# One DiT layer: modulated norms, two FFNs, convolution, attention and context

A Trainium2 kernel in Tile, and a series of changes to it. Each change is traced through the code, then its result is given.

The kernel runs one transformer layer over 1024 latent and 256 context tokens, with every large product split into high and low float32r parts and summed from three matmuls in PSUM. The class `Winograd` computes two 512-token chunks with seven products per pair of weight columns: `lefts` loads and combines the weights, `norm0` and `norm1` build the operands `r`, and `start` or `start_together` computes the first two products of some pairs early. SBUF activations share 38 `A` slots, weights share three `raw`, four `wh` and four `wl` slots, temporaries share eleven `t` slots, and PSUM is divided into five `s`, two `t` and one `o` bank. The opening interleaves modulation, token transposes and the first products through generators stepped by `run`. Tile orders reads and writes and hands out slots; while `strict[0]` is true, every instruction is marked by `keep_in_program_order`, and the instructions of each engine also keep their written order.

## The inputs

The reference program's inputs, by name, type and shape:

~~~text
x: float32 [1, 1024, 1024]
c: float32 [1, 1024]
ctx: float32 [1, 256, 1024]
c_ctx: float32 [1024]
w_mod: float32 [1, 1024, 9216]
b_mod: float32 [1, 9216]
norm1_g: float32 [1, 1024]
norm2_g: float32 [1, 1024]
norm3_g: float32 [1, 1024]
ffn1_w_in: float32 [1, 1024, 5632]
ffn1_w_out: float32 [1, 2816, 1024]
w_in: float32 [1, 1024, 6656]
conv_w: float32 [1, 3, 1024]
q_norm_g: float32 [1, 128]
k_norm_g: float32 [1, 128]
w_branch_conv: float32 [1, 1024, 1024]
w_branch_attn: float32 [1, 1024, 1024]
w_out: float32 [1, 1024, 1024]
ffn2_w_in: float32 [1, 1024, 5632]
ffn2_w_out: float32 [1, 2816, 1024]
final_g: float32 [1024]
~~~

## The kernel

This version passes the check below. Parts that the changes do not touch are left out, as marked.

~~~python
import math
from contextlib import ExitStack
import concourse.bass as bass
import concourse.tile as tile
from concourse import mybir
from concourse._compat import with_exitstack
from concourse.masks import make_identity
F32 = mybir.dt.float32
F32R = mybir.dt.float32r
I32 = mybir.dt.int32
AF = mybir.ActivationFunctionType
ALU = mybir.AluOpType
AX = mybir.AxisListType
PSUM = bass.MemoryType.PSUM
DRAM = bass.MemoryType.DRAM
P = 128
D = 1024
KD = D // P
L = 1024
CT = 256
FF = 2816
NH = FF // P
HD = 128
NQ = 8
NKV = 2
EPS = 1e-6
SCALE = HD ** -0.5
D_IN = 6656
O_BG, O_CG, O_VC, O_Q, O_K, O_V, O_GC, O_GA = 0, 1024, 2048, 3072, 4096, 4352, 4608, 5632
C0, C1, CC = ("l", 0, 512), ("l", 512, 512), ("c", 0, CT)
A_BUFS = 38
W_BUFS = 4
AHEAD = 2
SIDE_FROM = 6
STEPS = (0, 12, 12, 12, 10, 8, 14)
WAIT = 4
RESIDENT, AH2, AH3 = 2, 5, 6
SLOT = 1024
@with_exitstack
def tile_dit_layer(
    ctx: ExitStack,
    tc: tile.TileContext,
    x: bass.AP,
    c: bass.AP,
    ctxt: bass.AP,
    c_ctx: bass.AP,
    w_mod: bass.AP,
    b_mod: bass.AP,
    norm1_g: bass.AP,
    norm2_g: bass.AP,
    norm3_g: bass.AP,
    ffn1_w_in: bass.AP,
    ffn1_w_out: bass.AP,
    w_in: bass.AP,
# ... lines 55 to 59 left out
    w_out: bass.AP,
    ffn2_w_in: bass.AP,
    ffn2_w_out: bass.AP,
    final_g: bass.AP,
    rope: bass.AP,
    out: bass.AP,
):
    nc = tc.nc
    strict = [False]
    class Engine:
        def __init__(self, engine):
            self.engine = engine
        def __getattr__(self, name):
            def issue(*args, **kw):
                inst = getattr(self.engine, name)(*args, **kw)
                if strict[0]:
                    tc.keep_in_program_order(inst)
                return inst
            return issue
    act, dve, pool, pe, sp = (Engine(e) for e in (nc.scalar, nc.vector, nc.gpsimd, nc.tensor, nc.sync))
    const = ctx.enter_context(tc.tile_pool(name="const", bufs=1))
    apool = ctx.enter_context(tc.tile_pool(name="apool", bufs=A_BUFS))
    wpool = ctx.enter_context(tc.tile_pool(name="wpool", bufs=5))
    tpool = ctx.enter_context(tc.tile_pool(name="tpool", bufs=11))
    spool = ctx.enter_context(tc.tile_pool(name="spool", bufs=4))
    psum = ctx.enter_context(tc.tile_pool(name="psum", bufs=4, space=PSUM))
    dram = ctx.enter_context(tc.tile_pool(name="dram", bufs=1, space=DRAM))
    n_tiles = [0]
    def uniq(s):
        n_tiles[0] += 1
        return f"{s}_{n_tiles[0]}"
    def atile(name, shape=(P, SLOT), dt=F32):
        return apool.tile(list(shape), dt, tag="A", name=uniq(name))
    def ttile(name, n=512, dt=F32):
        t = tpool.tile([P, 512], dt, tag="t", name=uniq(name))
        return t[:, :n]
    def small(name, n, dt=F32):
        return spool.tile([P, n], dt, tag=f"s{n}_{name}", name=uniq(name))
    def ps_s(n=512):
        return psum.tile([P, 512], F32, tag="s", name=uniq("ps"), bufs=5)[:, :n]
    def ps_t(n=512):
        return psum.tile([P, 512], F32, tag="t", name=uniq("pt"), bufs=2)[:, :n]
    def ps_o(n=512):
        return psum.tile([P, 512], F32, tag="o", name=uniq("po"), bufs=1)[:, :n]
    def matmul(out, w, x, start, stop, pinned=False):
        inst = pe.matmul(out, w, x, start=start, stop=stop)
        if pinned:
            tc.keep_in_program_order(inst)
    def transpose(out, in_, pinned=False):
        n = in_.shape[0]
        inst = pe.transpose(out, in_, ident[:n, :n])
        if pinned:
            tc.keep_in_program_order(inst)
    def load(out, in_, pinned=False):
        inst = sp.dma_start(out=out, in_=in_)
        if pinned:
            tc.keep_in_program_order(inst)
    ident = const.tile([P, P], F32, name="ident")
    make_identity(nc, ident[:])
    ones = const.tile([P, 1], F32, name="ones")
    dve.memset(ones[:], 1.0)
    ones_r = const.tile([P, 1], F32R, name="ones_r")
    act.copy(out=ones_r[:], in_=ones[:])
    cols = const.tile([P, P], F32, name="cols")
    bcol = const.tile([P, 72], F32, name="bcol")
    voff, n_vec = {}, [0]
    def load_vectors(group, rows):
        raw = ttile("vraw", P)
        r0 = 0
        for name, v in rows:
            n = v.shape[0] // P
            load(out=raw[r0 : r0 + n, :], in_=v.rearrange("(a b) -> a b", b=P))
            voff[name] = n_vec[0] + r0
            r0 += n
        pv = ps_t(r0)
        transpose(pv, raw[:r0, :])
        dst = bcol[:] if group == "b" else cols[:, n_vec[0] : n_vec[0] + r0]
        dve.tensor_copy(out=dst, in_=pv)
        n_vec[0] += r0 if group != "b" else 0
    load_vectors(0, [("c", c[0]), ("cc", c_ctx), ("g1", norm1_g[0])])
    def col(name, k=0):
        o = voff[name] + k
        return cols[:, o : o + 1]
    silu_c = const.tile([P, 16], F32, name="silu_c")
    act.activation(out=silu_c[:], in_=cols[:, :16], func=AF.Silu)
    modl = const.tile([P, 72], F32, name="modl")
    modc = const.tile([P, 40], F32, name="modc")
    def split(src, hi, lo, lo_eng=None, hi_eng=None):
        if hi_eng is dve:
            dve.tensor_copy(out=hi, in_=src)
        else:
            act.copy(out=hi, in_=src)
        (lo_eng or dve).tensor_sub(out=lo, in0=src, in1=hi.bitcast(F32))
    def load_parts(name, src, pinned=False):
        t = atile(name, (P, 2, 512), F32R)
        raw = t[:, 1].bitcast(F32)
        load(raw, src, pinned)
        split(raw, t[:, 0], t[:, 1])
        return t
    def load_w(src, shape, lo_eng=None, pinned=False):
        raw = wpool.tile([P, SLOT], F32, tag="raw", name=uniq("raw"), bufs=3)
        hi = wpool.tile([P, SLOT], F32R, tag="wh", name=uniq("wh"), bufs=W_BUFS)
        lo = wpool.tile([P, SLOT], F32R, tag="wl", name=uniq("wl"), bufs=W_BUFS)
# ... lines 163 to 168 left out
    def load_cols(w, o, lo_eng=None, pinned=False):
        return load_w(w[:, o : o + P].rearrange("(k p) n -> p k n", p=P), (KD, P), lo_eng, pinned)
    def mm3(ps, terms, k0=0, k1=None):
        last = len(terms) - 1
        for i, (wh, wl, xh, xl) in list(enumerate(terms))[k0:k1]:
            matmul(ps, wh, xh, start=(i == 0), stop=False)
            matmul(ps, wh, xl, start=False, stop=False)
            matmul(ps, wl, xh, start=False, stop=(i == last))
# ... lines 177 to 200 left out
    def bcast(y, n):
        pr = ps_t(n)
        for j in range(n // P):
            transpose(pr[:, j * P : (j + 1) * P], y[:, j : j + 1].to_broadcast([P, P]), pinned=True)
        return pr
    def later_mod(m, halves=(0, 1), streams=None):
        if streams is None:
            streams = (0, 1) if m < 5 else (0,)
        for half in halves:
# ... lines 210 to 246 left out
            yield
    def fetch_mod(m, half):
        raws = []
        for kk in range(KD // 2):
            raw = atile("rawm", (P, 2, 512))
            o = m * D + half * 512
            load(out=raw[:], in_=w_mod[0, kk * 256 : (kk + 1) * 256, o : o + 512].rearrange("(a p) n -> p a n", p=P))
            raws.append(raw)
        return raws
    def column_adds(m, half, pm, streams):
        c0 = m * 8 + half * 4
        for i, v in enumerate(streams):
            dve.tensor_add(
                out=(modl, modc)[v][:, c0 : c0 + 4], in0=pm.rearrange("p (k v) -> p v k", v=len(streams))[:, i],
                in1=bcol[:, c0 : c0 + 4],
            )
    def first_mod(m, half, raws):
        sc = silu_c[:].rearrange("p (v k) -> p k v", k=KD)
        pr = ps_s()
# ... lines 266 to 276 left out
        yield
    def second_mod(m, half, raws):
        acc = ttile("macc")
        for k in range(KD):
            raw, s = raws[k // 2][:, k % 2], silu_c[:, k : k + 1]
            if k:
                dve.scalar_tensor_tensor(out=acc, in0=raw, scalar=s, in1=acc, op0=ALU.mult, op1=ALU.add)
            else:
                dve.tensor_scalar(out=acc, in0=raw, scalar1=s, scalar2=None, op0=ALU.mult)
            yield
        ah, al = ttile("acch", dt=F32R), ttile("accl", dt=F32R)
        split(acc, ah, al)
        yield
        pr = ps_s()
        matmul(pr[:1], ones_r[:], ah, start=True, stop=False)
        matmul(pr[:1], ones_r[:], al, start=False, stop=True)
        row = ttile("mrow")
        act.copy(out=row[:1], in_=pr[:1])
        yield
        pm = ps_t(4)
        for j in range(4):
            transpose(pm[:, j : j + 1], row[:1, j * P : (j + 1) * P])
        column_adds(m, half, pm, (0,))
        yield
    def norm_gain(name, m, gname):
        g = {}
        for s in "l" if m >= 5 else "lc":
            g[s] = const.tile([P, 8], F32, name=f"{name}_{s}")
            part_gain(g[s], m, gname, s, 0, 8)
        return g
    def part_gain(t, m, gname, s, a, b):
        mod, c0, o = (modl if s == "l" else modc), (m + 1) * 8, voff[gname]
        dve.tensor_scalar(
            out=t[:, a:b], in0=mod[:, c0 + a : c0 + b], scalar1=1.0, scalar2=math.sqrt(D), op0=ALU.add, op1=ALU.mult
        )
        dve.tensor_mul(out=t[:, a:b], in0=t[:, a:b], in1=cols[:, o + a : o + b])
    def half_gate(name, m):
        g = {}
        for s, mod in (("l", modl), ("c", modc)):
            if s == "c" and m >= 5:
                continue
            t = const.tile([P, 8], F32, name=f"{name}_{s}")
            dve.tensor_scalar(out=t[:], in0=mod[:, m * 8 : (m + 1) * 8], scalar1=0.5, scalar2=None, op0=ALU.mult)
            g[s] = t
        return g
    class Latents:
        def __init__(self, name):
            self.name, self.t = name, {}
        def pair(self, k, i):
            if (k, i) not in self.t:
                self.t[k, i] = atile(self.name, (P, 2, 512))
            return self.t[k, i]
        def __call__(self, k, ch):
            s, o, n = ch
            a = o % 512
            return self.pair(k % 4, o // 512)[:, k // 4, a : a + n]
    class Context:
        def __init__(self, name, dt=F32):
            self.t = [atile(name, (P, 4, CT), dt) for _ in range(2)]
        def __call__(self, k, ch=CC):
            return self.t[k // 4][:, k % 4]
    def sum_squares(xs, ch):
        n = ch[2]
        acc, acc2 = ttile("sq_acc", n), ttile("sq_acc2", n)
# ... lines 341 to 347 left out
        return acc
    def modulated_norm(xs, hh, hl, ch, gain, mod, m):
        s, o, n = ch
        acc = sum_squares(xs, ch)
# ... lines 352 to 367 left out
    def run(steps, n=None):
        if n is None:
            for _ in steps:
                pass
        else:
            for _ in range(n):
                next(steps, None)
    def out_pieces(w, js, spare=False):
        ws = {}
        for j in js:
            t = atile("raw") if spare else wpool.tile([P, SLOT], F32, tag="raw", name=uniq("raw"), bufs=3)
            load(t[:], w[j * P : (j + 1) * P, :])
            for half in range(2):
                wt = wpool.tile([P, 2, 512], F32R, tag="wh", name=uniq("wo"), bufs=W_BUFS)
# ... lines 382 to 384 left out
    class Winograd:
        def __init__(self, xs, gain, mod, m, pairs, plain=False, ahead=3, side_from=None):
            self.xs, self.gain, self.mod, self.m, self.plain = xs, gain, mod, m, plain
            self.r = {i: [None] * 4 for i in range(8)}
            self.side_from = side_from
            self.n_ahead, self.side, self.started, self.n_left = ahead, None, [], 0
            self.source, self.ready = self.lefts(pairs, side_from), []
        def keep(self, i, k, src, lo_eng=None):
            t = atile(f"r{i}", (P, 2, 512), F32R)
            split(src, t[:, 0], t[:, 1], lo_eng)
            self.r[i][k] = t
        def modulated(self, out, k, ch, pr):
            dve.tensor_mul(out=out, in0=self.xs(k, ch), in1=pr)
            self.shifted(out, k)
        def shifted(self, out, k):
            act.activation(
                out=out, in_=out, func=AF.Identity, scale=self.gain[:, k : k + 1],
                bias=self.mod[:, self.m * 8 + k : self.m * 8 + k + 1],
            )
        def norm0(self, in_place=False):
            acc = sum_squares(self.xs, C0)
            yield
            y = rstd_cols([acc], 512, D)
            yield
            pr = bcast(y, 512)
            self.h0 = [self.xs.pair(k, 0) if in_place else atile("h0", (P, 2, 512)) for k in range(4)]
            for i in range(2):
                for k in range(4):
                    h = self.h0[k][:, i]
                    self.modulated(h, k + 4 * i, C0, pr)
                    self.keep(1 + i, k, h, pool if i else None)
                yield
        def square(self, d):
# ... lines 418 to 423 left out
            elif d:
                dve.tensor_add(out=self.acc[0], in0=self.acc[0], in1=sq)
        def norm1(self):
            y = rstd_cols(self.acc, 512, D)
            yield
            pr = bcast(y, 512)
            yield
            t12, t22 = {}, {}
            def scaled(k):
                t22[k] = ttile("h22")
                if self.plain:
                    self.r[0][k] = atile("h12", (P, 2, 512))
                    t12[k] = self.r[0][k][:, 0]
                else:
                    t12[k] = ttile("h12")
                for t, i in ((t12[k], k), (t22[k], k + 4)):
                    dve.tensor_mul(out=t, in0=self.xs(i, C1), in1=pr)
                    self.shifted(t, i)
            scaled(0)
            for k in range(4):
                f, b12, b22 = self.h0[k], t12[k], t22[k]
                t1, t2, t3 = ttile("nt"), ttile("nt"), ttile("nt")
                pool.tensor_sub(out=t1, in0=b12, in1=f[:, 0])
                self.keep(3, k, b22)
                dve.tensor_sub(out=t3, in0=b22, in1=b12)
                if k < 3:
                    scaled(k + 1)
                dve.tensor_sub(out=t2, in0=b22, in1=t1)
                self.keep(7, k, t3)
                self.keep(5, k, t1, pool)
                self.keep(6, k, t2)
                dve.tensor_sub(out=t2, in0=t2, in1=f[:, 1])
                self.keep(4, k, t2, pool)
                yield
        def part_second(self, k):
            t = self.r[0][k]
            h = atile("r0", (P, 2, 512), F32R)
            split(t[:, 0], h[:, 0], h[:, 1])
            self.r[0][k] = h
        def parts(self, k, ch):
            t = self.r[(1, 2, 0, 3)[2 * (ch == C1) + k // 4]][k % 4]
            return t[:, 0], t[:, 1]
        def lefts(self, pairs, side_from):
            def cols(src):
                t = wpool.tile([P, SLOT], F32, tag="raw", name=uniq("raw"), bufs=3)
                load(t[:].rearrange("p (k n) -> p k n", n=P), src.rearrange("(k p) n -> p k n", p=P))
                return t[:, :512], t[:, 512:]
            def parts(src):
                tag = "wh" if self.side_from and 4 <= self.n_left < 8 else "wl"
                self.n_left += 1
                t = wpool.tile([P, 2, 512], F32R, tag=tag, name=uniq(tag), bufs=W_BUFS)
                split(src, t[:, 0], t[:, 1], self.lo_eng)
                return t
            n = self.n_ahead
            for a, _ in pairs[:n]:
                yield from map(parts, cols(a))
            for j, (wa, wb) in enumerate(pairs):
                side = side_from is not None and j >= side_from
                a, b = cols(wa), cols(wb)
                s1, s2, s3 = ttile("s1"), ttile("s2"), ttile("s3")
                pool.tensor_add(out=s1, in0=b[0], in1=b[1])
                pool.tensor_sub(out=s2, in0=s1, in1=a[0])
                pool.tensor_sub(out=s3, in0=a[0], in1=b[0])
                if j >= n:
                    yield from map(parts, a)
                yield parts(s2)
                yield parts(s3)
                if side:
                    yield parts(b[0])
                yield parts(b[1])
                yield parts(s1)
                pool.tensor_sub(out=s2, in0=a[1], in1=s2)
                yield parts(s2)
                if side_from is not None and j == side_from - 1:
                    for wa, wb in pairs[:side_from]:
                        yield from map(parts, cols(wa) + cols(wb))
        def prefetch(self, n, lo_engines=(None, None)):
            while len(self.ready) < n:
                self.lo_eng = lo_engines[len(self.ready) % 2]
                w = next(self.source, None)
                if w is None:
                    break
                self.ready.append(w)
        def left(self):
            self.prefetch(4)
            return self.ready.pop(0)
        def terms(self, ps, w, i, k):
            r = self.r[i][k]
            wh, wl = (w[:, v, k * P : (k + 1) * P] for v in range(2))
            matmul(ps, wh, r[:, 0], start=k == 0, stop=False)
            matmul(ps, wh, r[:, 1], start=False, stop=False)
            matmul(ps, wl, r[:, 0], start=False, stop=k == 3)
        def product(self, i):
            w, ps = self.left(), ps_s()
            for k in range(4):
                self.terms(ps, w, i, k)
            if self.side:
                self.side(i, w)
            return ps
        def first(self):
            u, c = ttile("u"), ttile("c")
            act.copy(out=u, in_=self.product(1))
            dve.tensor_add(out=c, in0=u, in1=self.product(2))
            return u, c
        def start(self, norm):
            for i in range(self.n_ahead):
                t = wpool.tile([P, 2, 512], F32, tag="wh", name=uniq("uc"), bufs=W_BUFS)
                u, c = t[:, 0], t[:, 1]
                act.copy(out=u, in_=self.product(1))
                run(norm, 1)
                dve.tensor_add(out=c, in0=u, in1=self.product(2))
                if i < RESIDENT:
                    self.started.append((u, c))
                else:
                    ucd = dram.tile([P, 2, 512], F32, name=uniq("ucd"))
                    sp.dma_start(out=ucd[:], in_=t[:])
                    self.started.append(ucd)
            run(norm)
        def start_together(self):
            n = self.n_ahead
            ws = [self.ready.pop(0) for _ in range(2 * n)]
            uc = [atile("uc", (P, 2, 512)) for _ in range(n)]
            ps = [ps_s() for _ in range(n)]
            def together(i, js, ps):
                for k in range(4):
                    for j in js:
                        self.terms(ps[j], ws[2 * j + i - 1], i, k)
            for js in ((0, 1), (2, 3)):
                together(1, js, ps)
                yield
                for j in js:
                    act.copy(out=uc[j][:, 0], in_=ps[j])
                yield
            for js in ((0, 1), (2, 3)):
                p2 = {j: ps_s() for j in js}
                together(2, js, p2)
                yield
                for j in js:
                    dve.tensor_add(out=uc[j][:, 1], in0=uc[j][:, 0], in1=p2[j])
                    self.started.append((uc[j][:, 0], uc[j][:, 1]))
                yield
        def fetch(self):
            if self.started and not isinstance(self.started[0], tuple):
                u, c = ttile("u"), ttile("c")
                for i, t in enumerate((u, c)):
                    load(t, self.started[0][:, i])
                self.started[0] = u, c
        def next_first(self):
            if not self.started:
                return self.first()
            self.fetch()
            uc = self.started.pop(0)
            self.fetch()
            return uc
        def second(self, u):
            v, b = ttile("v"), ttile("b")
            dve.tensor_add(out=u, in0=u, in1=self.product(6))
            dve.tensor_add(out=v, in0=u, in1=self.product(7))
            if self.side:
                self.side(0, self.left())
            dve.tensor_sub(out=b, in0=v, in1=self.product(4))
            return v, b
        def third(self, u, v):
            p5 = self.product(5)
            dve.tensor_add(out=v, in0=v, in1=p5)
            dve.tensor_add(out=u, in0=u, in1=p5)
            dve.tensor_add(out=u, in0=u, in1=self.product(3))
            return u, v
        def ffn(self, w_o, gate, last_chunks, after):
            def hidden(a, b, j, ch):
                if j % 2 == 0:
                    t = atile("hid", (P, 2, 512), F32R)
                    g = t[:, 0], t[:, 1]
                else:
                    g = ttile("gh", dt=F32R), ttile("gl", dt=F32R)
                act.activation(out=a, in_=a, func=AF.Silu)
                dve.tensor_mul(out=a, in0=a, in1=b)
                split(a, *g)
                hid[j, ch] = g
            for pr in range(NH // 2):
                hid = {}
                js = (2 * pr, 2 * pr + 1)
                if pr == 0:
                    self.start(self.norm1())
                for j in js:
                    u, c = self.next_first()
                    v, b = self.second(u)
                    hidden(c, b, j, C0)
                    hidden(*self.third(u, v), j, C1)
                ws = out_pieces(w_o, js)
                if pr < NH // 2 - 1:
                    self.prefetch(3)
                for ch in (C0, C1) if pr < NH // 2 - 1 else last_chunks:
                    s, o, n = ch
                    full = (C0, C1)[o // 512]
                    a = o - full[1]
                    for dt in range(KD):
                        po = ps_s(n)
                        c = (dt % 4) * P
                        terms = []
                        for j in (2 * pr, 2 * pr + 1):
                            wt = ws[j, dt // 4]
                            gh, gl = hid[j, full]
                            terms.append((wt[:, 0, c : c + P], wt[:, 1, c : c + P], gh[:, a : a + n], gl[:, a : a + n]))
                        mm3(po, terms)
                        dve.scalar_tensor_tensor(
                            out=xs(dt, ch), in0=po, scalar=gate[:, dt : dt + 1], in1=xs(dt, ch),
                            op0=ALU.mult, op1=ALU.add,
                        )
                        if pr == NH // 2 - 1:
                            after(ch, dt)
    xs, xc = Latents("x"), Context("xc")
    def fetch_tokens(ch):
        s, o, n = ch
        src = x[0] if s == "l" else ctxt[0]
        toks = []
        for j in range(n // P):
            t = atile("xtok")
            load(out=t[:], in_=src[o + j * P : o + (j + 1) * P, :])
            toks.append(t)
        return toks
    def turn_tokens(ch, toks, engines=("dve", "act")):
        s, o, n = ch
        for k in range(KD):
            pt = (ps_o if k % 2 else ps_t)(n)
            for j, t in enumerate(toks):
                transpose(pt[:, j * P : (j + 1) * P], t[:, k * P : (k + 1) * P])
            dst = (xc if s == "c" else xs)(k, ch)
            if engines[k % 2] == "act":
                act.copy(out=dst, in_=pt)
            else:
                dve.tensor_copy(out=dst, in_=pt)
            yield
    strict[0] = False
    load_vectors("b", [("b", b_mod[0])])
    raws10 = fetch_mod(1, 0)
    t0 = fetch_tokens(C0)
    raws00 = fetch_mod(0, 0)
    mod10, mod00 = first_mod(1, 0, raws10), first_mod(0, 0, raws00)
    def column_pairs(w, offsets):
        return [tuple(w[:, o : o + P] for o in ab) for ab in offsets]
    ffn_offsets = [(j * P, FF + j * P) for j in range(NH)]
    gain1 = {s: const.tile([P, 8], F32, name=f"gain1_{s}") for s in "lc"}
    half1 = Winograd(xs, gain1["l"], modl, 0, column_pairs(ffn1_w_in[0], ffn_offsets), ahead=4, side_from=SIDE_FROM)
    def squares(ch, turn):
        accs = [ttile("sq_acc")]
        for k in range(KD):
            run(turn, 1)
            sq = ttile("sq") if k else accs[0]
            act.activation(out=sq, in_=xs(k, ch), func=AF.Square)
            if k == KD - 1:
                accs.append(sq)
            elif k:
                pool.tensor_add(out=accs[0], in0=accs[0], in1=sq)
            yield accs
    run(mod10, 2)
    for accs in squares(C0, turn_tokens(C0, t0, ("dve", "dve"))):
        pass
    run(mod10)
    for s in "lc":
        part_gain(gain1[s], 0, "g1", s, 0, 4)
    half1.prefetch(8, lo_engines=(dve, pool))
    raws11 = fetch_mod(1, 1)
    t1 = fetch_tokens(C1)
    raws01 = fetch_mod(0, 1)
    tx = fetch_tokens(CC)
    run(mod00, 1)
    y = rstd_cols(accs, 512, D)
    run(mod00)
    pr = bcast(y, 512)
    half1.h0 = h0 = [atile("h0", (P, 2, 512)) for _ in range(4)]
    def scaled(k, i):
        dve.tensor_mul(out=h0[k][:, i], in0=xs(k + 4 * i, C0), in1=pr)
    scaled(0, 0)
    scaled(1, 0)
    for k in range(4):
        half1.shifted(h0[k][:, 0], k)
        half1.keep(1, k, h0[k][:, 0])
        if k < 2:
            scaled(k + 2, 0)
    start = half1.start_together()
    run(start, 1)
    mod11, mod01 = second_mod(1, 1, raws11), second_mod(0, 1, raws01)
    for k in range(4):
        scaled(k, 1)
    run(mod11, 8)
    run(start, 3)
    turned = squares(C1, turn_tokens(C1, t1))
    run(mod11, 1)
    run(turned, 2)
    run(mod11, 1)
    for k in range(6):
        accs = next(turned)
        run(mod01, 2 if k < 2 else 1)
    half1.acc = accs
    norm1 = half1.norm1()
    run(mod11)
    part_gain(gain1["l"], 0, "g1", "l", 4, 8)
    run(mod01, 1)
    run(norm1, 1)
    run(mod01)
    for k in range(4):
        half1.shifted(h0[k][:, 1], k + 4)
        half1.keep(2, k, h0[k][:, 1])
    run(norm1, 1)
    run(start, 1)
    run(norm1, 1)
    half1.prefetch(3)
    strict[0] = False
    run(start)
    run(norm1)
    run(turn_tokens(CC, tx))
    load_vectors(1, [
        ("g2", norm2_g[0]), ("g3", norm3_g[0]), ("gf", final_g), ("qg", q_norm_g[0]),
        ("kg", k_norm_g[0]), ("w0", conv_w[0, 0]), ("w1", conv_w[0, 1]), ("w2", conv_w[0, 2]),
    ])
    xd = dram.tile([KD, P, L], F32, name="xd")
    cxd = dram.tile([2, P, 4 * CT], F32, name="cxd")
    hd = dram.tile([NH, P, L], F32, name="hd")
    zd = dram.tile([KD, P, L], F32, name="zd")
    yd = dram.tile([KD, P, L], F32, name="yd")
    gcd = dram.tile([KD, P, L], F32, name="gcd")
    gad = dram.tile([KD, P, L], F32, name="gad")
    for ch in (C0, C1):
        for k in range(KD):
            sp.dma_start(out=xd[k, :, ch[1] : ch[1] + 512], in_=xs(k, ch))
    for i in range(2):
        sp.dma_start(out=cxd[i], in_=xc.t[i][:].rearrange("p a b -> p (a b)"))
    hc = Context("h1ch", F32R), Context("h1cl", F32R)
    normc = modulated_norm(xc, *hc, CC, gain1, mods, 0)
    def all_later_mods():
        yield from later_mod(1, (1,), (1,))
        yield from later_mod(0, (1,), (1,))
        part_gain(gain1["c"], 0, "g1", "c", 4, 8)
        for _ in normc:
            yield
        for m in range(2, 9):
            yield from later_mod(m)
    steps = all_later_mods()
    hid_c = {}
    def side(j, bank=ps_o):
        pc = bank()
        def do(i, w):
            if i not in (0, 1, 2, 4):
                return
            dst, k0 = pc[:, :CT] if i in (1, 2) else pc[:, CT:], 4 * (i in (2, 4))
            for k in range(4):
                wh, wl = (w[:, v, k * P : (k + 1) * P] for v in range(2))
                xh, xl = hc[0](k0 + k), hc[1](k0 + k)
                matmul(dst, wh, xh, start=k0 + k == 0, stop=False)
                matmul(dst, wh, xl, start=False, stop=False)
                matmul(dst, wl, xh, start=False, stop=k0 + k == 7)
            if i == 4:
                if j % 2 == 0:
# ... lines 778 to 784 left out
    def spill(a, b, j, ch):
        act.activation(out=a, in_=a, func=AF.Silu)
        dve.tensor_mul(out=a, in0=a, in1=b)
        sp.dma_start(out=hd[j, :, ch[1] : ch[1] + 512], in_=a)
    c_acc = Context("cacc")
    def context_out(j):
# ... lines 791 to 793 left out
        for d in range(0, KD, 2):
            po = ps_s()
            for e in range(2):
                cc = ((d + e) % 4) * P
                mm3(po[:, e * CT : (e + 1) * CT], [
                    (*(ws[i, d // 4][:, v, cc : cc + P] for v in range(2)), g[:, 2 * (i % 2)], g[:, 2 * (i % 2) + 1])
                    for i in (j - 1, j)
                ])
            acc = c_acc.t[d // 4][:, d % 4 : d % 4 + 2].rearrange("p a b -> p (a b)")
            if j == 1:
                act.copy(out=acc, in_=po)
            else:
                dve.tensor_add(out=acc, in0=acc, in1=po)
    for j in range(NH):
        half1.side = side(j) if j >= SIDE_FROM else None
        u, c = half1.next_first()
        v, b = half1.second(u)
        spill(c, b, j, C0)
        spill(*half1.third(u, v), j, C1)
        run(steps, STEPS[min(j, len(STEPS) - 1)])
        if j == SIDE_FROM - 1:
            for i in range(SIDE_FROM):
                do = side(i, ps_s)
                for step in (1, 2, 0, 4):
                    do(step, half1.left())
                if i % 2:
                    context_out(i)
        elif j >= SIDE_FROM and j % 2:
            context_out(j)
    gate1 = half_gate("gate1", 2)
    for d in range(0, KD, 2):
        t = ttile("cx")
        src = cxd[d // 4, :, (d % 4) * CT : (d % 4 + 2) * CT]
        sp.dma_start(out=t, in_=src)
        for e in range(2):
            te = t[:, e * CT : (e + 1) * CT]
            dve.scalar_tensor_tensor(
                out=te, in0=c_acc(d + e), scalar=gate1["c"][:, d + e : d + e + 1], in1=te, op0=ALU.mult, op1=ALU.add
            )
        sp.dma_start(out=src, in_=t)
    wi = w_in[0]
    mix_offsets = []
    for i in range(KD):
        mix_offsets += [(O_CG + i * P, O_VC + i * P), (O_BG + i * P, O_GC + i * P)]
        if i % 2:
            mix_offsets.append((O_GA + (i - 1) * P, O_GA + i * P))
    xs = Latents("x1")
    mix = Winograd(xs, None, modl, 3, column_pairs(wi, mix_offsets), plain=True, ahead=AH2)
    norms2, norm1, gain2 = mix.norm0(in_place=True), mix.norm1(), {}
    for ch in (C0, C1):
        o = ch[1]
        hs = []
        for j in range(NH):
            hs.append(load_parts("hid", hd[j, :, o : o + 512]))
        for k in range(KD):
            sp.dma_start(out=xs(k, ch), in_=xd[k, :, o : o + 512])
        n_done = 0
        for ds in ((0, 1, 2), (3, 4, 5), (6, 7)):
            ps = {d: ps_s() for d in ds}
            for j0, j1 in ((0, 8), (8, 16), (16, NH)):
                for d in ds:
                    wh, wl = load_w(
                        ffn1_w_out[0][j0 * P : j1 * P, d * P : (d + 1) * P].rearrange("(k p) n -> p k n", p=P),
                        (j1 - j0, P),
                    )
                    for j in range(j0, j1):
                        w, v = wh[:, j - j0], wl[:, j - j0]
                        matmul(ps[d], w, hs[j][:, 0], start=j == 0, stop=False)
                        matmul(ps[d], w, hs[j][:, 1], start=False, stop=False)
# ... lines 863 to 866 left out
                    elif n_done == 1:
                        run(steps)
                        gain2.update(norm_gain("gain2", 3, "g2"))
                        mix.gain = gain2["l"]
                    elif n_done in (2, 4, 6, 8):
                        run(norms2, 1)
            for d in ds:
                dve.scalar_tensor_tensor(
                    out=xs(d, ch), in0=ps[d], scalar=gate1["l"][:, d : d + 1], in1=xs(d, ch),
                    op0=ALU.mult, op1=ALU.add,
                )
                sp.dma_start(out=xd[d, :, o : o + 512], in_=xs(d, ch))
                if ch == C1:
                    mix.square(d)
    mix.prefetch(4)
    mix.start(norm1)
    h_ctx = Context("h2ch", F32R), Context("h2cl", F32R)
    xc = Context("xc2")
    for i in range(2):
        sp.dma_start(out=xc.t[i][:].rearrange("p a b -> p (a b)"), in_=cxd[i])
    normc2 = modulated_norm(xc, h_ctx[0], h_ctx[1], CC, gain2, mods, 3)
    def mixed():
        u, a0 = mix.next_first()
        v, b0 = mix.second(u)
        a1, b1 = mix.third(u, v)
        return (C0, a0, b0), (C1, a1, b1)
    def gate(dst, j, ch, g):
        act.activation(out=g, in_=g, func=AF.Sigmoid)
        sp.dma_start(out=dst[j, :, ch[1] : ch[1] + 512], in_=g)
# ... lines 896 to 919 left out
    def h_hi(k, ch):
        return h_ctx[0](k) if ch == CC else mix.parts(k, ch)[0]
    def h_lo(k, ch):
        return h_ctx[1](k) if ch == CC else mix.parts(k, ch)[1]
    def load_256(o):
        return [
            load_w(wi[h * 512 : (h + 1) * 512, o : o + 256].rearrange("(k p) n -> p k n", p=P), (4, 256))
            for h in range(2)
        ]
    def proj_256(ps, w, ch, o):
        mm3(ps, [
            (h_hi(k, ch)[:, o : o + P], h_lo(k, ch)[:, o : o + P], w[k // 4][0][:, k % 4], w[k // 4][1][:, k % 4])
            for k in range(KD)
        ])
# ... lines 934 to 937 left out
    def v_tile(kt):
        if kt < 2:
            return v_ctx[:, kt], v_ctx[:, 2 + kt]
        return v_hi[(kt - 2) // 4][:, (kt - 2) % 4], v_lo[(kt - 2) // 4][:, (kt - 2) % 4]
# ... lines 942 to 1022 left out
    ys, w_conv = {}, {}
    def conv_weights(*js):
        for j in js:
            w_conv[j] = load_cols(w_bc[0], j * P, pinned=j < 4)
    def conv_inputs(ch):
        ys[ch] = [load_parts("y", yd[k, :, ch[1] : ch[1] + 512], pinned=True) for k in range(KD)]
# ... lines 1029 to 1040 left out
    conv_weights(3)
    def conv_out(js, between=lambda: None):
        for ch in (C0, C1):
            o = ch[1]
# ... lines 1045 to 1059 left out
    class Unit:
        def __init__(self, hd, ch):
            self.hd, self.ch, self.g = hd, ch, hd // (NQ // NKV)
        def begin(self):
            o = self.ch[1]
            self.qs = wpool.tile([P, 2, 512], F32R, tag="wl", name=uniq("qs"), bufs=W_BUFS)
            split(q_f[self.hd][:, o : o + 512], self.qs[:, 0], self.qs[:, 1])
            self.pc = atile("pc", (P, 4, CT))
            self.pl = []
            self.rsum = small("rsum", 4)
        def scores(self, qt):
# ... lines 1071 to 1079 left out
            if self.hd == 0 and self.ch[1] == 0 and qt < 2:
                pl = wpool.tile([P, SLOT], F32, tag="raw", name=uniq("pl"), bufs=3)
# ... lines 1082 to 1094 left out
        def turn(self, kt):
            pt = ps_t()
            for qt in range(4):
                src = self.pc[:, qt, kt * P : (kt + 1) * P] if kt < 2 else self.pl[qt][:, (kt - 2) * P : (kt - 1) * P]
                transpose(pt[:, qt * P : (qt + 1) * P], src)
            pts = wpool.tile([P, 2, 512], F32R, tag="wh", name=uniq("pts"), bufs=W_BUFS)
            split(pt, pts[:, 0], pts[:, 1])
            return pts
# ... lines 1103 to 1122 left out
        def second(self):
            turned = {}
            for kt in range(10 + AHEAD):
                if kt < 10:
                    turned[kt] = self.turn(kt)
                if kt >= AHEAD:
                    self.values(kt - AHEAD, turned.pop(kt - AHEAD))
                yield
            self.output()
# ... lines 1132 to 1134 left out
    def merge(j, ch):
        if j not in wa:
            wa[j] = load_cols(w_ba[0], j * P)
        w, o = wa[j], ch[1]
        ga, z = ttile("ga"), ttile("z")
        sp.dma_start(out=ga, in_=gad[j, :, o : o + 512])
        sp.dma_start(out=z, in_=zd[j, :, o : o + 512])
        ps = ps_s()
        mm3(ps, [
            (w[0][:, k], w[1][:, k], o_hi[k][:, o : o + 512], o_lo[k][:, o : o + 512]) for k in range(KD)
# ... lines 1145 to 1158 left out
            run(before, 3)
        run(before)
    before = units[-1].second()
    run(before, 4)
    merge(0, C0)
    run(before, 4)
    merge(1, C0)
    run(before)
    for j in range(KD):
        for ch in (C0, C1):
            if (j, ch) not in ((0, C0), (1, C0)):
                merge(j, ch)
    xs = Latents("x2")
    gain3 = norm_gain("gain3", 6, "g3")
    gate3 = half_gate("gate3", 8)
    fast = Winograd(xs, gain3["l"], modl, 6, column_pairs(ffn2_w_in[0], ffn_offsets), ahead=AH3)
    first = fast.norm0()
    for ch in (C0, C1):
        o = ch[1]
        for d in range(KD):
            w = load_cols(w_out[0], d * P)
            load(xs(d, ch), xd[d, :, o : o + 512])
            ps = ps_s()
            mm3(ps, [
                (w[0][:, k], w[1][:, k], m_hi[k][:, o : o + 512], m_lo[k][:, o : o + 512]) for k in range(KD)
            ])
            dve.scalar_tensor_tensor(
                out=xs(d, ch), in0=ps, scalar=modl[:, 40 + d : 41 + d], in1=xs(d, ch), op0=ALU.mult, op1=ALU.add
            )
            if ch == C1:
                fast.square(d)
                if d in (0, 1):
                    run(first, 1)
                if d == 2:
                    run(first)
    gf = const.tile([P, 8], F32, name="gfin")
    dve.tensor_scalar(
        out=gf[:], in0=cols[:, voff["gf"] : voff["gf"] + 8], scalar1=math.sqrt(D), scalar2=None, op0=ALU.mult
    )
    def final(ch):
        s, o, n = ch
        acc = sum_squares(xs, ch)
        yk = []
        for k in range(KD):
            y = atile("yf")
            act.activation(out=y[:, :n], in_=xs(k, ch), func=AF.Copy, scale=gf[:, k : k + 1])
            yk.append(y)
        rstd = rstd_cols([acc], n, D)
        yield
        for j in range(n // P):
            ot = atile("ot")
            for half in range(2):
                pt = ps_s()
                for i in range(4):
                    transpose(pt[:, i * P : (i + 1) * P], yk[half * 4 + i][:, j * P : (j + 1) * P])
                oh = ot[:, half * 512 : (half + 1) * 512]
                if half:
                    act.activation(out=oh, in_=pt, func=AF.Copy, scale=rstd[:, j : j + 1])
                else:
                    dve.tensor_scalar(out=oh, in0=pt, scalar1=rstd[:, j : j + 1], scalar2=None, op0=ALU.mult)
# ... lines 1219 to 1221 left out
    def after2(ch, d):
        if ch == last_chunks[1] and d == KD - 1:
            run(finals[0], 1)
        if ch == last_chunks[2] and d == KD // 2:
            run(finals[0])
            run(finals[1], 1)
# ... lines 1228 to 1230 left out
_INS = [
# ... lines 1232 to 1235 left out
_OUTS = [((1, 1024, 1024), "float32")]
# ... lines 1237 to 1247 left out
def kernel(**inputs):
# ... lines 1249 to 1255 left out
    for name in _INS:
        a = _np.ascontiguousarray(inputs[name])
        arrays[f"in_{name}_dram"] = a
        args.append(nc.dram_tensor(f"in_{name}_dram", a.shape, _mybir.dt.from_np(a.dtype), kind="ExternalInput").ap())
    a = _rope_tables()
    arrays["in_rope_dram"] = a
    args.append(nc.dram_tensor("in_rope_dram", a.shape, _mybir.dt.from_np(a.dtype), kind="ExternalInput").ap())
    for i, (shape, dtype) in enumerate(_OUTS):
        dt = _mybir.dt.from_np(_np.dtype(dtype))
        args.append(nc.dram_tensor(f"out_{i}_dram", shape, dt, kind="ExternalOutput").ap())
# ... lines 1266 to 1271 left out
~~~

## The check

Each version is built for the chip and then run in the instruction-level simulator with its race detector on. The run must end, and the outputs must be finite and agree with the reference within bounds. A version can fail by a data race (a PSUM bank conflict among them), a semaphore race, a deadlock, NaN or inf, wrong values, a read of memory that it has not written, or a refusal by the build. The simulator fills memory that was never written with NaN and refuses most reads of bytes that still belong to an earlier tile. Tile gives a tile its slot at its first write; tiles of one tag take their slots in the order in which the code first writes them, while other ready work may be reordered; a deadlock over slots is found when the kernel is built.

## Change 1, to the kernel above

~~~diff
--- before.py
+++ after.py
@@ -34,7 +34,6 @@
 SIDE_FROM = 6
 STEPS = (0, 12, 12, 12, 10, 8, 14)
 WAIT = 4
-RESIDENT, AH2, AH3 = 2, 5, 6
 SLOT = 1024
 @with_exitstack
 def tile_dit_layer(
@@ -469,7 +468,7 @@
                 load(t[:].rearrange("p (k n) -> p k n", n=P), src.rearrange("(k p) n -> p k n", p=P))
                 return t[:, :512], t[:, 512:]
             def parts(src):
-                tag = "wh" if self.side_from and 4 <= self.n_left < 8 else "wl"
+                tag = "wh" if self.n_ahead == 4 and 4 <= self.n_left < 8 else "wl"
                 self.n_left += 1
                 t = wpool.tile([P, 2, 512], F32R, tag=tag, name=uniq(tag), bufs=W_BUFS)
                 split(src, t[:, 0], t[:, 1], self.lo_eng)
@@ -526,18 +525,13 @@
             dve.tensor_add(out=c, in0=u, in1=self.product(2))
             return u, c
         def start(self, norm):
-            for i in range(self.n_ahead):
+            for _ in range(self.n_ahead):
                 t = wpool.tile([P, 2, 512], F32, tag="wh", name=uniq("uc"), bufs=W_BUFS)
                 u, c = t[:, 0], t[:, 1]
                 act.copy(out=u, in_=self.product(1))
                 run(norm, 1)
                 dve.tensor_add(out=c, in0=u, in1=self.product(2))
-                if i < RESIDENT:
-                    self.started.append((u, c))
-                else:
-                    ucd = dram.tile([P, 2, 512], F32, name=uniq("ucd"))
-                    sp.dma_start(out=ucd[:], in_=t[:])
-                    self.started.append(ucd)
+                self.started.append((u, c))
             run(norm)
         def start_together(self):
             n = self.n_ahead
@@ -562,19 +556,8 @@
                     dve.tensor_add(out=uc[j][:, 1], in0=uc[j][:, 0], in1=p2[j])
                     self.started.append((uc[j][:, 0], uc[j][:, 1]))
                 yield
-        def fetch(self):
-            if self.started and not isinstance(self.started[0], tuple):
-                u, c = ttile("u"), ttile("c")
-                for i, t in enumerate((u, c)):
-                    load(t, self.started[0][:, i])
-                self.started[0] = u, c
         def next_first(self):
-            if not self.started:
-                return self.first()
-            self.fetch()
-            uc = self.started.pop(0)
-            self.fetch()
-            return uc
+            return self.started.pop(0) if self.started else self.first()
         def second(self, u):
             v, b = ttile("v"), ttile("b")
             dve.tensor_add(out=u, in0=u, in1=self.product(6))
@@ -654,7 +637,7 @@
             else:
                 dve.tensor_copy(out=dst, in_=pt)
             yield
-    strict[0] = False
+    strict[0] = True
     load_vectors("b", [("b", b_mod[0])])
     raws10 = fetch_mod(1, 0)
     t0 = fetch_tokens(C0)
@@ -838,7 +821,7 @@
         if i % 2:
             mix_offsets.append((O_GA + (i - 1) * P, O_GA + i * P))
     xs = Latents("x1")
-    mix = Winograd(xs, None, modl, 3, column_pairs(wi, mix_offsets), plain=True, ahead=AH2)
+    mix = Winograd(xs, None, modl, 3, column_pairs(wi, mix_offsets), plain=True)
     norms2, norm1, gain2 = mix.norm0(in_place=True), mix.norm1(), {}
     for ch in (C0, C1):
         o = ch[1]
@@ -1171,7 +1154,7 @@
     xs = Latents("x2")
     gain3 = norm_gain("gain3", 6, "g3")
     gate3 = half_gate("gate3", 8)
-    fast = Winograd(xs, gain3["l"], modl, 6, column_pairs(ffn2_w_in[0], ffn_offsets), ahead=AH3)
+    fast = Winograd(xs, gain3["l"], modl, 6, column_pairs(ffn2_w_in[0], ffn_offsets))
     first = fast.norm0()
     for ch in (C0, C1):
         o = ch[1]
~~~

This drops `RESIDENT`, `fetch` and the DRAM parking of started pairs, returns `mix` and `fast` to the default `ahead=3`, keys `parts` on `n_ahead == 4`, and sets `strict[0] = True` for the opening. Two things are to be checked: whether the four `out_pieces` tiles can get `wh` slots while an unused `uc` tile remains, and whether the opening, held in program order, frees each slot before its next tile needs it.

`fast.start` writes three `uc` tiles of tag `wh`, and `pr == 0` consumes two of them. One stays, so three slots serve the tiles `ws[0, 0]`, `ws[0, 1]`, `ws[1, 0]` and `ws[1, 1]`, written in that order; only the last waits. C0's `dt` 0 to 3 read `ws[0, 0]` and `ws[1, 0]` and finish. `dt` 4 to 7 run their `ws[0, 1]` terms and keep four of the five `s` banks. C1's `dt` 0 to 3 need only `ws[0, 0]` and `ws[1, 0]` and pass through the fifth bank. Both tiles then fall free and `ws[1, 1]` gets a slot.

While `strict[0]` is true, tag `A` needs at most 31 of 38: eight `x`, four each of `h0`, `r1`, `r2` and `uc`, two `xtok` and five from the first trip of `norm1`. Only `half1` has `n_ahead == 4`, so its eight parts fill `wl` and `wh` four each. `together(1, (0, 1))` and `together(2, (0, 1))` empty `wl` before `half1.prefetch(3)` adds three. Each release stands earlier in the program than the next request.

Verdict: it passes the check.

Result: the version passed the check.

## Change 2, to the kernel above

~~~diff
--- before.py
+++ after.py
@@ -31,9 +31,10 @@
 A_BUFS = 38
 W_BUFS = 4
 AHEAD = 2
-SIDE_FROM = 6
+SIDE_FROM = 8
 STEPS = (0, 12, 12, 12, 10, 8, 14)
 WAIT = 4
+AH1, WH = 8, (4, 5, 6, 7, 10, 11, 14, 15)
 RESIDENT, AH2, AH3 = 2, 5, 6
 SLOT = 1024
 @with_exitstack
@@ -468,15 +469,24 @@
                 t = wpool.tile([P, SLOT], F32, tag="raw", name=uniq("raw"), bufs=3)
                 load(t[:].rearrange("p (k n) -> p k n", n=P), src.rearrange("(k p) n -> p k n", p=P))
                 return t[:, :512], t[:, 512:]
+            def half_cols(src, half):
+                t = wpool.tile([P, SLOT], F32, tag="raw", name=uniq("raw"), bufs=3)[:, :512]
+                src = src[half * 512 : (half + 1) * 512]
+                load(t.rearrange("p (k n) -> p k n", n=P), src.rearrange("(k p) n -> p k n", p=P))
+                return t
             def parts(src):
-                tag = "wh" if self.side_from and 4 <= self.n_left < 8 else "wl"
+                tag = "wh" if self.side_from and self.n_left in WH else "wl"
                 self.n_left += 1
                 t = wpool.tile([P, 2, 512], F32R, tag=tag, name=uniq(tag), bufs=W_BUFS)
                 split(src, t[:, 0], t[:, 1], self.lo_eng)
                 return t
             n = self.n_ahead
-            for a, _ in pairs[:n]:
+            m = 4 if self.side_from else n
+            for a, _ in pairs[:m]:
                 yield from map(parts, cols(a))
+            for half in range(2):
+                for a, _ in pairs[m:n]:
+                    yield parts(half_cols(a, half))
             for j, (wa, wb) in enumerate(pairs):
                 side = side_from is not None and j >= side_from
                 a, b = cols(wa), cols(wb)
@@ -535,32 +545,42 @@
                 if i < RESIDENT:
                     self.started.append((u, c))
                 else:
-                    ucd = dram.tile([P, 2, 512], F32, name=uniq("ucd"))
-                    sp.dma_start(out=ucd[:], in_=t[:])
-                    self.started.append(ucd)
+                    self.put_aside(t)
             run(norm)
+        def put_aside(self, t):
+            ucd = dram.tile([P, 2, 512], F32, name=uniq("ucd"))
+            sp.dma_start(out=ucd[:], in_=t[:])
+            self.started.append(ucd)
         def start_together(self):
             n = self.n_ahead
-            ws = [self.ready.pop(0) for _ in range(2 * n)]
-            uc = [atile("uc", (P, 2, 512)) for _ in range(n)]
-            ps = [ps_s() for _ in range(n)]
+            ws = [self.ready.pop(0) for _ in range(8)]
+            ps = [ps_s() for _ in range(4)]
             def together(i, js, ps):
                 for k in range(4):
                     for j in js:
                         self.terms(ps[j], ws[2 * j + i - 1], i, k)
+            uc = {}
             for js in ((0, 1), (2, 3)):
                 together(1, js, ps)
+                for j in js:
+                    uc[j] = atile("uc", (P, 2, 512))
+                    act.copy(out=uc[j][:, 0], in_=ps[j])
                 yield
-                for j in js:
-                    act.copy(out=uc[j][:, 0], in_=ps[j])
+            for j in range(4, n):
+                p1 = self.product(1)
+                uc[j] = atile("uc", (P, 2, 512))
+                act.copy(out=uc[j][:, 0], in_=p1)
                 yield
             for js in ((0, 1), (2, 3)):
                 p2 = {j: ps_s() for j in js}
                 together(2, js, p2)
-                yield
                 for j in js:
                     dve.tensor_add(out=uc[j][:, 1], in0=uc[j][:, 0], in1=p2[j])
                     self.started.append((uc[j][:, 0], uc[j][:, 1]))
+                yield
+            for j in range(4, n):
+                dve.tensor_add(out=uc[j][:, 1], in0=uc[j][:, 0], in1=self.product(2))
+                self.put_aside(uc[j])
                 yield
         def fetch(self):
             if self.started and not isinstance(self.started[0], tuple):
@@ -654,7 +674,6 @@
             else:
                 dve.tensor_copy(out=dst, in_=pt)
             yield
-    strict[0] = False
     load_vectors("b", [("b", b_mod[0])])
     raws10 = fetch_mod(1, 0)
     t0 = fetch_tokens(C0)
@@ -664,7 +683,7 @@
         return [tuple(w[:, o : o + P] for o in ab) for ab in offsets]
     ffn_offsets = [(j * P, FF + j * P) for j in range(NH)]
     gain1 = {s: const.tile([P, 8], F32, name=f"gain1_{s}") for s in "lc"}
-    half1 = Winograd(xs, gain1["l"], modl, 0, column_pairs(ffn1_w_in[0], ffn_offsets), ahead=4, side_from=SIDE_FROM)
+    half1 = Winograd(xs, gain1["l"], modl, 0, column_pairs(ffn1_w_in[0], ffn_offsets), ahead=AH1, side_from=SIDE_FROM)
     def squares(ch, turn):
         accs = [ttile("sq_acc")]
         for k in range(KD):
@@ -685,6 +704,7 @@
     half1.prefetch(8, lo_engines=(dve, pool))
     raws11 = fetch_mod(1, 1)
     t1 = fetch_tokens(C1)
+    half1.prefetch(10)
     raws01 = fetch_mod(0, 1)
     tx = fetch_tokens(CC)
     run(mod00, 1)
@@ -715,6 +735,7 @@
     for k in range(6):
         accs = next(turned)
         run(mod01, 2 if k < 2 else 1)
+    run(start, 2)
     half1.acc = accs
     norm1 = half1.norm1()
     run(mod11)
@@ -728,8 +749,10 @@
     run(norm1, 1)
     run(start, 1)
     run(norm1, 1)
-    half1.prefetch(3)
-    strict[0] = False
+    run(start, 1)
+    for _ in range(3):
+        run(norm1, 1)
+        run(start, 1)
     run(start)
     run(norm1)
     run(turn_tokens(CC, tx))
~~~

This starts eight column pairs of `half1` instead of four, loads the added ones by `half_cols`, parks the last four `uc` tiles in DRAM through `put_aside`, and moves `SIDE_FROM` to 8. Two things are to be checked: whether `lefts` yields weights in the order and tags in which `start_together` consumes and frees them, and whether eight `uc` tiles fit the 38 `A` slots beside the tiles of `norm1`.

`lefts` yields parts 0 to 7 from `cols`, then 8 to 11 as first halves and 12 to 15 as second halves of pairs 4 to 7. `start_together` pops eight, then runs `product(1)` and later `product(2)` over pairs 4 to 7, the same order. `together(1, ...)` frees `wl` parts 0 and 2 for 8 and 9, and `wh` parts 4 and 6 for 10 and 11. Parts 12 to 15 take the slots of 8 to 11 once those products end. `SIDE_FROM` equals `AH1`, so the first side pair, 8, passes `if j >= n` and gets its `a` parts.

Before the `k` loop of `norm1`, tag `A` holds eight `x`, four each of `h0`, `r1` and `r2`, eight `uc` and two `xtok`: 30. Trip 0 leaves 34. Trip 1 reaches 38, because `h0[1]` is last read before `keep(4, k, t2, pool)`. Next, `put_aside` frees one, and the stores to `xd`, free to run early, release four C0 `x` tiles: 33. Trip 2 peaks at 37. C1's `x` tiles then leave too, so trip 3 fits.

Verdict: it passes the check.

Result: the version passed the check.

## Change 3, to the kernel above

This one passes the check and is taken as given; a later change starts from it.

~~~diff
--- before.py
+++ after.py
@@ -469,7 +469,7 @@
                 load(t[:].rearrange("p (k n) -> p k n", n=P), src.rearrange("(k p) n -> p k n", p=P))
                 return t[:, :512], t[:, 512:]
             def parts(src):
-                tag = "wh" if self.side_from and 4 <= self.n_left < 8 else "wl"
+                tag = "wh" if self.n_ahead == 4 and 4 <= self.n_left < 8 else "wl"
                 self.n_left += 1
                 t = wpool.tile([P, 2, 512], F32R, tag=tag, name=uniq(tag), bufs=W_BUFS)
                 split(src, t[:, 0], t[:, 1], self.lo_eng)
@@ -526,7 +526,7 @@
             dve.tensor_add(out=c, in0=u, in1=self.product(2))
             return u, c
         def start(self, norm):
-            for i in range(self.n_ahead):
+            for _ in range(self.n_ahead):
                 t = wpool.tile([P, 2, 512], F32, tag="wh", name=uniq("uc"), bufs=W_BUFS)
                 u, c = t[:, 0], t[:, 1]
                 act.copy(out=u, in_=self.product(1))
@@ -654,7 +654,7 @@
             else:
                 dve.tensor_copy(out=dst, in_=pt)
             yield
-    strict[0] = False
+    strict[0] = True
     load_vectors("b", [("b", b_mod[0])])
     raws10 = fetch_mod(1, 0)
     t0 = fetch_tokens(C0)
@@ -1171,7 +1171,7 @@
     xs = Latents("x2")
     gain3 = norm_gain("gain3", 6, "g3")
     gate3 = half_gate("gate3", 8)
-    fast = Winograd(xs, gain3["l"], modl, 6, column_pairs(ffn2_w_in[0], ffn_offsets), ahead=AH3)
+    fast = Winograd(xs, gain3["l"], modl, 6, column_pairs(ffn2_w_in[0], ffn_offsets))
     first = fast.norm0()
     for ch in (C0, C1):
         o = ch[1]
~~~

## Change 4, on top of change 2

~~~diff
--- before.py
+++ after.py
@@ -722,12 +722,12 @@
         if k < 2:
             scaled(k + 2, 0)
     start = half1.start_together()
-    run(start, 1)
+    run(start, 2)
     mod11, mod01 = second_mod(1, 1, raws11), second_mod(0, 1, raws01)
     for k in range(4):
         scaled(k, 1)
     run(mod11, 8)
-    run(start, 3)
+    run(start, 2)
     turned = squares(C1, turn_tokens(C1, t1))
     run(mod11, 1)
     run(turned, 2)
~~~

This runs the second step of `start_together` before `second_mod` begins and `scaled(k, 1)` is issued, and two steps instead of three after `run(mod11, 8)`. Two things are to be checked: whether the weights and `ps_s` banks of `together(1, (2, 3))` are obtainable at the earlier point, and whether the later `run(start, ...)` calls still reach each product after the `keep` calls that write its operands.

The second step runs `together(1, (2, 3))`. Its weights are parts 4 and 6, which `half1.prefetch(8, ...)` has already placed in `wh`, and its operands `r[1]` come from the `keep(1, k, ...)` loop above. The first step copies `ps[0]` and `ps[1]` out itself, so the two steps use at most four of five `s` banks, and `second_mod` has not asked for one. Tag `A` holds four `x`, twelve tiles of `raws11`, `t1` and `raws01`, two of `tx`, and four each of `h0` and `r1`: 26, and four `uc` make 30 of 38. The `t` bank `pr` waits for `scaled(k, 1)`, but the step asks for no `t` bank.

The calls before the `keep(2, k, ...)` loop now run 2, 2 and 2 steps. These six are two `together(1, ...)` and four `product(1)`, which read only `r[1]`. The seventh, `together(2, (0, 1))`, is the `run(start, 1)` after that loop, so `r[2]` is written first. Parts 8 and 9 take the `wl` slots that step one frees, and 10 and 11 the `wh` slots that step two frees.

Verdict: it passes the check.

Result: the version passed the check.

## Change 5, on top of change 3

~~~diff
--- before.py
+++ after.py
@@ -526,7 +526,7 @@
             dve.tensor_add(out=c, in0=u, in1=self.product(2))
             return u, c
         def start(self, norm):
-            for _ in range(self.n_ahead):
+            for i in range(self.n_ahead):
                 t = wpool.tile([P, 2, 512], F32, tag="wh", name=uniq("uc"), bufs=W_BUFS)
                 u, c = t[:, 0], t[:, 1]
                 act.copy(out=u, in_=self.product(1))
@@ -1171,7 +1171,7 @@
     xs = Latents("x2")
     gain3 = norm_gain("gain3", 6, "g3")
     gate3 = half_gate("gate3", 8)
-    fast = Winograd(xs, gain3["l"], modl, 6, column_pairs(ffn2_w_in[0], ffn_offsets))
+    fast = Winograd(xs, gain3["l"], modl, 6, column_pairs(ffn2_w_in[0], ffn_offsets), ahead=AH3)
     first = fast.norm0()
     for ch in (C0, C1):
         o = ch[1]
~~~

This restores `i` as the loop variable of `start` and `ahead=AH3` for `fast`, leaving `strict[0] = True` over the opening and the `n_ahead == 4` test in `parts`. Two things are to be checked: whether the opening, kept in program order, releases every slot and bank before a later instruction needs it, and whether the `n_ahead == 4` test gives the weights of `half1`, `mix` and `fast` tags with room for them.

While `strict[0]` is true, `half1.prefetch(8, ...)` fills four `wl` and four `wh` slots. `together(1, (0, 1))` reads the `wl` parts 0 and 2, and `together(2, (0, 1))` reads 1 and 3, so `wl` is empty when `half1.prefetch(3)` adds three. Its two `raw` tiles fit three slots.

In tag `A`, `raws11` ends with the eight steps of `run(mod11, 8)`, and `t1` and `raws01` end in the loop `for k in range(6):`. The count is 30 while `x` of C1 is written, 22 after that loop, 26 with `r2`, and at most 31 of 38 in the first trip of `norm1`. In PSUM, `ps[0]` and `ps[1]` are copied before `ps[2]` is written, and the bank from `bcast` is read out by `scaled(k, 1)` before the next transposes ask for a `t` bank. Every release precedes the next request.

`half1`, `mix` and `fast` have `n_ahead` 4, 5 and 6. Only `half1` uses `wh` for parts 4 to 7, while `mix` and `fast` draw on `wl`. Their `start` keeps two `uc` tiles in `wh`, and `fast`'s two are consumed in `pr == 0` of `ffn`, which leaves four slots for `out_pieces`.

Verdict: it passes the check.

Result: the version passed the check.

## Change 6, on top of change 1

~~~diff
--- before.py
+++ after.py
@@ -468,7 +468,7 @@
                 load(t[:].rearrange("p (k n) -> p k n", n=P), src.rearrange("(k p) n -> p k n", p=P))
                 return t[:, :512], t[:, 512:]
             def parts(src):
-                tag = "wh" if self.n_ahead == 4 and 4 <= self.n_left < 8 else "wl"
+                tag = "wh" if self.side_from and 4 <= self.n_left < 8 else "wl"
                 self.n_left += 1
                 t = wpool.tile([P, 2, 512], F32R, tag=tag, name=uniq(tag), bufs=W_BUFS)
                 split(src, t[:, 0], t[:, 1], self.lo_eng)
@@ -525,7 +525,7 @@
             dve.tensor_add(out=c, in0=u, in1=self.product(2))
             return u, c
         def start(self, norm):
-            for _ in range(self.n_ahead):
+            for i in range(self.n_ahead):
                 t = wpool.tile([P, 2, 512], F32, tag="wh", name=uniq("uc"), bufs=W_BUFS)
                 u, c = t[:, 0], t[:, 1]
                 act.copy(out=u, in_=self.product(1))
@@ -821,7 +821,7 @@
         if i % 2:
             mix_offsets.append((O_GA + (i - 1) * P, O_GA + i * P))
     xs = Latents("x1")
-    mix = Winograd(xs, None, modl, 3, column_pairs(wi, mix_offsets), plain=True)
+    mix = Winograd(xs, None, modl, 3, column_pairs(wi, mix_offsets), plain=True, ahead=4)
     norms2, norm1, gain2 = mix.norm0(in_place=True), mix.norm1(), {}
     for ch in (C0, C1):
         o = ch[1]
@@ -1154,7 +1154,7 @@
     xs = Latents("x2")
     gain3 = norm_gain("gain3", 6, "g3")
     gate3 = half_gate("gate3", 8)
-    fast = Winograd(xs, gain3["l"], modl, 6, column_pairs(ffn2_w_in[0], ffn_offsets))
+    fast = Winograd(xs, gain3["l"], modl, 6, column_pairs(ffn2_w_in[0], ffn_offsets), ahead=4)
     first = fast.norm0()
     for ch in (C0, C1):
         o = ch[1]
~~~

This gives `mix` and `fast` `ahead=4`, so `start` keeps four `uc` tiles each, and it makes `parts` choose `wh` by `side_from` instead of `n_ahead`; the renamed loop variable is unused. Two things are to be checked: whether the first `out_pieces` of `ffn` can get its `wh` slots while started pairs remain unused, and whether `mix`'s four `uc` tiles free `wh` before later weights need it.

`fast.start` fills all four `wh` slots with `uc` tiles, and in `pr == 0` the loop `for j in js:` consumes two. `out_pieces` writes `ws[0, 0]`, `ws[0, 1]`, `ws[1, 0]`, `ws[1, 1]` in that order. The first two take the freed slots and `ws[1, 0]` waits. Each C0 `po` begins with three matmuls for `j` 0 and ends with three for `j` 1. `dt` 0 to 3 begin on `ws[0, 0]` and `dt` 4 on `ws[0, 1]`, so five unfinished sums hold all five `s` banks.

The held `ws` tiles are last read by C1's `po`, whose banks come later in tag `s`. The held `uc` tiles are read by `second` for pairs 2 and 3, whose `product(6)` also needs a later `s` bank. The banks wait for `ws[1, 0]`, it waits for `wh`, and `wh` waits for a bank. Prefetched weights fill `wl` behind them.

`mix` is not stuck: with `side_from` None its weights go to `wl`, and the products that finish its pairs need no `wh` slot. The build stops in `ffn`.

Verdict: it deadlocks.

Result: the version deadlocked.

~~~text
DeadlockException: Deadlock detected!
Tile wl_3523_19939 (needed by I-19940, InstTensorCopy from kernel.py::73) is waiting for a slot of tag 'wl' of pool 'wpool' (bufs=4); all of that tag's slots are held by wl_3487_19711, wl_3491_19734, wl_3493_19752, wl_3521_19921.
Tile wo_3501_19785 (needed by I-19786, InstTensorCopy from kernel.py::73) is waiting for a slot of tag 'wh' of pool 'wpool' (bufs=4); all of that tag's slots are held by uc_3402_19363, uc_3424_19442, wo_3498_19777, wo_3499_19780.
Tile ps_3508_19831 (needed by I-19832, InstMatmult from kernel.py::73) is waiting for a slot of tag 's' of pool 'psum' (bufs=5); all of that tag's slots are held by ps_3503_19791, ps_3504_19799, ps_3505_19807, ps_3506_19815, ps_3507_19823.
[cut]
~~~

## Change 7, on top of change 2

~~~diff
--- before.py
+++ after.py
@@ -469,24 +469,15 @@
                 t = wpool.tile([P, SLOT], F32, tag="raw", name=uniq("raw"), bufs=3)
                 load(t[:].rearrange("p (k n) -> p k n", n=P), src.rearrange("(k p) n -> p k n", p=P))
                 return t[:, :512], t[:, 512:]
-            def half_cols(src, half):
-                t = wpool.tile([P, SLOT], F32, tag="raw", name=uniq("raw"), bufs=3)[:, :512]
-                src = src[half * 512 : (half + 1) * 512]
-                load(t.rearrange("p (k n) -> p k n", n=P), src.rearrange("(k p) n -> p k n", p=P))
-                return t
             def parts(src):
-                tag = "wh" if self.side_from and self.n_left in WH else "wl"
+                tag = "wh" if self.n_ahead == 4 and 4 <= self.n_left < 8 else "wl"
                 self.n_left += 1
                 t = wpool.tile([P, 2, 512], F32R, tag=tag, name=uniq(tag), bufs=W_BUFS)
                 split(src, t[:, 0], t[:, 1], self.lo_eng)
                 return t
             n = self.n_ahead
-            m = 4 if self.side_from else n
-            for a, _ in pairs[:m]:
+            for a, _ in pairs[:n]:
                 yield from map(parts, cols(a))
-            for half in range(2):
-                for a, _ in pairs[m:n]:
-                    yield parts(half_cols(a, half))
             for j, (wa, wb) in enumerate(pairs):
                 side = side_from is not None and j >= side_from
                 a, b = cols(wa), cols(wb)
@@ -735,7 +726,6 @@
     for k in range(6):
         accs = next(turned)
         run(mod01, 2 if k < 2 else 1)
-    run(start, 2)
     half1.acc = accs
     norm1 = half1.norm1()
     run(mod11)
@@ -749,10 +739,8 @@
     run(norm1, 1)
     run(start, 1)
     run(norm1, 1)
-    run(start, 1)
-    for _ in range(3):
-        run(norm1, 1)
-        run(start, 1)
+    half1.prefetch(3)
+    strict[0] = False
     run(start)
     run(norm1)
     run(turn_tokens(CC, tx))
@@ -861,7 +849,7 @@
         if i % 2:
             mix_offsets.append((O_GA + (i - 1) * P, O_GA + i * P))
     xs = Latents("x1")
-    mix = Winograd(xs, None, modl, 3, column_pairs(wi, mix_offsets), plain=True, ahead=AH2)
+    mix = Winograd(xs, None, modl, 3, column_pairs(wi, mix_offsets), plain=True)
     norms2, norm1, gain2 = mix.norm0(in_place=True), mix.norm1(), {}
     for ch in (C0, C1):
         o = ch[1]
@@ -1194,7 +1182,7 @@
     xs = Latents("x2")
     gain3 = norm_gain("gain3", 6, "g3")
     gate3 = half_gate("gate3", 8)
-    fast = Winograd(xs, gain3["l"], modl, 6, column_pairs(ffn2_w_in[0], ffn_offsets), ahead=AH3)
+    fast = Winograd(xs, gain3["l"], modl, 6, column_pairs(ffn2_w_in[0], ffn_offsets))
     first = fast.norm0()
     for ch in (C0, C1):
         o = ch[1]
~~~

This removes `half_cols`, keys the `wh` tag on `n_ahead == 4`, restores the shorter ending of the opening with `prefetch(3)`, and returns `mix` and `fast` to `ahead=3`; `half1` keeps `ahead=AH1`. Two things are to be checked: whether `start_together`'s products for pairs 4 to 7 pop the halves meant for them, and whether `half1`'s prefetched weights fit the `wl` slots until their products run.

`lefts` now yields parts 8 to 15 pair by pair, both halves of 4, then of 5, 6 and 7. `start_together` pops 8 to 11 for `product(1)` of pairs 4 to 7, so pair 5 would multiply pair 4's second half by `r[1]`. Those wrong values need a run, and the build comes first.

`half1` has `n_ahead` 8, so the test is false and every part takes `wl`. Parts 0 to 3 fill it. `together(1, (0, 1))` frees 0 and 2, which go to 4 and 5; within `together(1, (2, 3))` part 4 gives its slot to 6, and 6 to 7. Now `wl` holds 1, 3, 5 and 7, all read only by `together(2, ...)`.

Part 8 waits for a slot, and with it `product(1)` of pair 4, its `s` bank and the copy into `uc[4]`. The `p2` banks follow that bank in tag `s`, and the `r2` operands follow `uc[4]` in tag `A`, so `together(2, ...)` cannot begin and the circle closes. C1's `x` tiles also follow `uc[4]`, so `turn_tokens` leaves both `t` banks and the `o` bank full.

Verdict: it deadlocks.

Result: the version deadlocked.

~~~text
DeadlockException: Deadlock detected!
Tile po_119_521 (needed by I-522, InstMatmult from kernel.py::75) is waiting for a slot of tag 'o' of pool 'psum' (bufs=1); all of that tag's slots are held by po_110_493.
Tile pt_122_533 (needed by I-534, InstMatmult from kernel.py::75) is waiting for a slot of tag 't' of pool 'psum' (bufs=2); all of that tag's slots are held by pt_108_485, pt_115_508.
Tile wl_63_276 (needed by I-277, InstTensorCopy from kernel.py::75) is waiting for a slot of tag 'wl' of pool 'wpool' (bufs=4); all of that tag's slots are held by wl_44_231, wl_47_239, wl_50_247, wl_53_255.
Tile raw_160_691 (needed by I-692, InstDMACopy from kernel.py::75) is waiting for a slot of tag 'raw' of pool 'wpool' (bufs=3); all of that tag's slots are held by raw_101_460, raw_62_274, raw_96_437.
[cut]
~~~
